# A change to a kernel

A Trainium2 kernel in raw Bass for eight cores. Each change is traced through the code before it is run; then its result is given, and at the end why.

## The inputs

From the reference program:

~~~python
D_MODEL = 2048
BATCH = 1
SEQ = 1024
DEPTH = 1
CHUNK = 64
N_MEM = 256
EPS = 1e-6
A_HEADS = 16
A_KV_HEADS = 2
A_HEAD_DIM = 64
WINDOW = 128
WINDOW_CHUNKS = WINDOW // CHUNK
A_WIDTH = A_HEADS * A_HEAD_DIM
B_HEADS = 4
B_HEAD_DIM = 128
B_WIDTH = B_HEADS * B_HEAD_DIM
IDX_HEADS = 4
IDX_DIM = 64
TOPK_MAX = 256
Q_BLOCK = 128
C_HEADS = 4
C_HEAD_DIM = 128
C_WIDTH = C_HEADS * C_HEAD_DIM
MIX_WIDTH = A_WIDTH + B_WIDTH + C_WIDTH
N_BUCKETS = 32
MAX_DISTANCE = 1024
N_BIAS_HEADS = A_HEADS + B_HEADS
SPLIT_SIZES = (A_WIDTH, A_KV_HEADS * A_HEAD_DIM, A_KV_HEADS * A_HEAD_DIM,
               B_WIDTH, B_WIDTH, B_WIDTH,
               IDX_HEADS * IDX_DIM, IDX_DIM, IDX_HEADS,
               C_WIDTH, MIX_WIDTH)
IN_WIDTH = sum(SPLIT_SIZES)
kernel_name = "hybrid_chunk_causal_swa_dsa_memory_block"
_drawn_inputs = setup_inputs
def setup_inputs(seed: int = 0) -> dict:
    key = jax.random.key(seed)
    ks = jax.random.split(key, 10)
    f32 = jnp.float32
    x = jax.random.normal(ks[0], (BATCH, SEQ, D_MODEL), f32)
    mem = jax.random.normal(ks[1], (BATCH, N_MEM, D_MODEL), f32)
    g_norm = 1.0 + 0.01 * jax.random.normal(ks[2], (DEPTH, D_MODEL), f32)
    w_in = jax.random.normal(ks[3], (DEPTH, D_MODEL, IN_WIDTH), f32) * D_MODEL ** -0.5
    sinks = jax.random.normal(ks[4], (DEPTH, A_HEADS), f32)
    rel_bias = 0.5 * jax.random.normal(ks[5], (N_BUCKETS, N_BIAS_HEADS), f32)
    g_mem = 1.0 + 0.01 * jax.random.normal(ks[6], (DEPTH, D_MODEL), f32)
    w_mem_kv = jax.random.normal(ks[7], (DEPTH, D_MODEL, 2 * C_WIDTH), f32) * D_MODEL ** -0.5
    w_out = jax.random.normal(ks[8], (DEPTH, MIX_WIDTH, D_MODEL), f32) * MIX_WIDTH ** -0.5
    g_final = 1.0 + 0.01 * jax.random.normal(ks[9], (D_MODEL,), f32)
    return {"x": x, "mem": mem, "g_norm": g_norm, "w_in": w_in, "sinks": sinks,
            "rel_bias": rel_bias, "g_mem": g_mem, "w_mem_kv": w_mem_kv,
            "w_out": w_out, "g_final": g_final}
def setup_inputs(seed=0):
    import zlib
    import numpy as np
    out = dict(_drawn_inputs(seed))
    spreads = {}
    factors = {'g_norm': 8.0, 'sinks': 8.0, 'g_mem': 8.0, 'g_final': 5.571}
    for name, (base, spread) in spreads.items():
        noise = np.random.default_rng([zlib.crc32(name.encode()), seed]).standard_normal(out[name].shape)
        drawn = base * np.exp(spread * noise) if base else spread * noise
        out[name] = __import__('jax').numpy.asarray(drawn.astype(out[name].dtype))
    for name, factor in factors.items():
        out[name] = (out[name] * factor).astype(out[name].dtype)
    return out
~~~

## The kernel

This version passes the check below. Parts that the changes do not touch are left out, as marked.

~~~python
import math
from contextlib import ExitStack
import concourse.bass as bass
from concourse import mybir
F32 = mybir.dt.float32
F32R = mybir.dt.float32r
BF16 = mybir.dt.bfloat16
F16 = mybir.dt.float16
I32 = mybir.dt.int32
ALU = mybir.AluOpType
ACT = mybir.ActivationFunctionType
AX = mybir.AxisListType
P = 128
CORES = 8
SEQ, D = 1024, 2048
KT = D // P
NB = SEQ // P
NMEM = 256
EPS = 1e-6
CHUNK = 64
NCHUNK = SEQ // CHUNK
TOPK = 256
ROUNDS = 32
NBUCKET, MAXDIST = 32, 1024
AH, BH, CH, IH = 16, 4, 4, 4
PAIRS = AH // 2
A_SCALE = 64 ** -0.5
BC_SCALE = 128 ** -0.5
IDX_SCALE = 64 ** -0.5
IW_SCALE = IH ** -0.5
MASKED = -3.0e38
BARRED = -1.0e38
C_AQ, C_AK, C_AV = 0, 1024, 1152
C_BQ, C_BK, C_BV = 1280, 1792, 2304
C_IQ, C_IK, C_IW = 2816, 3072, 3136
C_CQ, C_GATE = 3140, 3652
IQW = IH * CHUNK + IH
QW = IQW + 256 + 512
FIXED, FREE = 5, 3
SLOTS = 1 + FIXED + FREE
SLOT_PLACE = [0] + list(range(NB))
SLOT_COLS = SLOTS * P
GROUPS = [(0, P), (P, P * (1 + FIXED))] + [(P * (1 + FIXED + i), P * (2 + FIXED + i)) for i in range(FREE)]
def halves(core):
    low = [i <= core // 2 for i in range(1, FREE + 1)]
    blocks = list(range(FIXED)) + [i if low[i - 1] else FIXED + i - 1 - core // 2 for i in range(1, FREE + 1)]
    return low, blocks
OWN_TILES = 3 * KT + KT // 2
S_EARLY, S_INDEX = 6, 8
GROUP = [5, 5, 6, 5, 5, 6, 8, 8]
GROUP_END = [sum(GROUP[:g + 1]) for g in range(len(GROUP))]
T_A = [(m, half) for half in range(2) for m in range(PAIRS)]
T_C = [(m, half) for half in range(2) for m in range(12, 16)]
T_B = [(m, half) for half in range(2) for m in range(8, 12)]
T_ORDER = T_A + T_C + T_B
T_BETWEEN = 4
# ... lines 57 to 86 left out
PLAN = plan()
AT = {entry: n for n, entry in enumerate(PLAN)}
ENTRIES = len(PLAN)
NRAW, NW, NX, NXW, NRING, NMT = 5, 4, 3, 4, 12, 4
NSQ = 5
WARM = 10
WW = 1032
LOOK = 6
def tile_width(kind):
    return {"Q": QW, "IK": KT * CHUNK, "q": 512}.get(kind, 1024)
def has_tile(kind, i):
    return kind in ("Q", "q", "O", "MK", "U", "V", "T") or (kind == "IK" and i == 0)
TILES = [n for n, (kind, i) in enumerate(PLAN) if has_tile(kind, i)]
TILE = {n: t for t, n in enumerate(TILES)}
KIND = [PLAN[n][0] for n in TILES]
SPLIT = [kind not in ("q", "V") for kind in KIND]
IN_RING = [SPLIT[t] and KIND[t] != "IK" for t in range(len(TILES))]
LAST_USE = [n + 1 if PLAN[n][0] == "MK" else n for n in TILES]
RING_TILES = [t for t in range(len(TILES)) if IN_RING[t]]
RING = {t: r for r, t in enumerate(RING_TILES)}
SPLITS = [0]
for _t in range(len(TILES)):
    SPLITS.append(SPLITS[-1] + SPLIT[_t])
SPLIT_TILES = [t for t in range(len(TILES)) if SPLIT[t]]
def split_step(t):
    if KIND[t] == "IK":
        return AT["Q", KT - 3]
    r = RING[t]
    if r < NW - 1:
        return -1
    free = 0 if r < NW else LAST_USE[RING_TILES[r - NW]] + 1
    return max(free, TILES[t] - LOOK)
SPLIT_AT = {}
# ... lines 120 to 123 left out
CHOOSE_BESIDE = {0: (4,), 5: (1, 2, 4), 6: (1, 3, 5), 8: (1, 3, 5, 7)}
CHOOSE_AT = []
# ... lines 126 to 128 left out
BY_POOL = [KIND[t] == "O" and (split_step(t) in CHOOSE_AT or PLAN[split_step(t)][0] == "q" and split_step(t) > AT["O", 4])
           for t in range(len(TILES))]
AHEAD_AT = AT["S", S_EARLY - 2]
AHEAD = [TILE[AT["O", i]] for i in range(NRAW)]
POOL_LOWS, DVE_LOWS = [0], [0]
# ... lines 134 to 136 left out
TILE_FROM, W_TILES, X_TILES = {}, 0, 0
# ... lines 138 to 144 left out
M0, T0 = AT["MK", 0], AT["T", 0]
A_L_AT = [M0 + 4 * j for j in range(PAIRS)]
A_T_AT = [n + 3 for n in A_L_AT]
A_V_AT = [n + 5 for n in A_L_AT]
A_Y_AT = [n + 7 for n in A_L_AT]
C_L_AT = [T0 + 1, T0 + 4]
C_T_AT = [T0 + 4, T0 + 7]
C_V_AT = [T0 + 6, T0 + 11]
C_Y_AT = [T0 + 8, T0 + 13]
B_S_AT = [T0 + 2, T0 + 5]
B_P_AT = [T0 + 10, T0 + 11, T0 + 12, T0 + 13, T0 + 14]
CQ_AT = M0 + 1
KZ_AT, AQ_AT = AT["O", 52], AT["O", 54]
SCORE_AT = [AT["q", S_EARLY + 1], AT["S", S_EARLY], AT["q", S_EARLY + 2], AT["S", S_EARLY + 1]]
SUMS_AT = AT["q", S_INDEX]
TURN_AT = [AT["O", 0], AT["O", 1]]
W_AT = AT["O", 2]
CHOSEN_AT = [M0 + 2 + 2 * i for i in range(8)]
STEP_DONE = [6 + 3 * r for r in range(ROUNDS)]
NARROWED = STEP_DONE[-1]
CONSTS = 96
MASK_MOVE_AT = AT["MK", 10]
BIAS_AT = AT["MV", 12]
PIECES = 2 * (NMEM // P)
PIECE = D // 2
PIECE_AT = [AT["O", i] for i in (2, 8, 14, 20)]
PIECE_WAIT = 5
MEM_RSTD_AT = AT["O", 28]
MEM_TURN_AT = AT["O", 36]
TA_BUILD_AT, TB_BUILD_AT = AT["q", S_INDEX], AT["S", S_INDEX - 1]
TA_AT = [AT["O", i] for i in (18, 22, 26, 30)]
TA_MASK_AT = [n + 6 for n in TA_AT]
TB_AT = AT["O", 36]
GATE_AT = [AT["O", 33], AT["O", 49]]
SILU_AT = [AT["O", 36], AT["O", 50]]
PAIR_END = [AT["O", KT * (p + 1) - 1] + 1 for p in range(3)] + [M0]
KST_AT = AT["O", 12]
RES_AT = [AT["T", 7], AT["T", 9]]
GF_AT = [AT["U", 4], AT["U", 6]]
RECS_AT = AT["U", 2]
ST_AT = AT["O", GROUP_END[-1]]
ST_ACT = (4, 5, 8)
QUERY_AFTER_MEM = 15
B_EXP_AT, B_SUM_AT = B_S_AT[1] + 2, B_S_AT[1] + 4
B_Y_AT = AT["T", len(T_A) + len(T_C) - 1]
U_PLACES = ((0, 1, 2, 3), (4, 5, 6, 7))
LINE_AT = [AT["Q", 4], AT["Q", 12]]
BQ_AT, IQ_AT, OWN_SCALED_AT = AT["q", 0], AT["IK", 3], AT["IK", 0]
BQ_COPY_AT, IQ_COPY_AT = AT["IK", 1], AT["IK", 2]
V_ASK = {AT["U", 2 * p + 5]: p for p in range(6)}
V_ASK.update({AT["T", len(T_A) + T_BETWEEN + p - 6]: p for p in (6, 7)})
X_LEAD = 3
LINE_STORE_AT = AT["IK", 3]
LINE_L, LINE_H, LINE_F, LINE_A = 0, 192, 896, 1472
LINE = 1792
A_ROW, B_ROW, B_ROWS_AT, QB = LINE - LINE_A, 1536, 16 * (LINE - LINE_A), 4
LINE_STORES, TABLE_BUILDS = 1 + BH, 1 + len(GROUPS)
END_HALF = [AT["T", T_ORDER.index((11, half))] for half in range(2)]
FINAL = [(0, 512, 4), (512, 1024, 5), (1024, 1536, 2), (1536, 1792, 3), (1792, 2048, 3)]
EARLY = 2
FINAL_AT = [END_HALF[0] + 1, END_HALF[0] + 2]
class Semaphores:
    def __init__(self, sem):
# ... lines 208 to 254 left out
        self.q_low = sem("q_low")
        self.ikT_act = sem("ikT_act")
        self.ikT_dve = sem("ikT_dve")
        self.idx_ready = sem("idx_ready")
        self.relu_ready = sem("relu_ready")
        self.idx_added = sem("idx_added")
        self.w_scaled = sem("w_scaled")
        self.w_masked = sem("w_masked")
        self.narrowed = sem("narrowed")
        self.sel_done = sem("sel_done")
        self.mask_moved = sem("mask_moved")
        self.mask_max = sem("mask_max")
        self.tbm_ready = sem("tbm_ready")
        self.own_evac = sem("own_evac")
        self.gate_tanh = sem("gate_tanh")
        self.sg_ready = sem("sg_ready")
        self.st_evA = sem("st_evA")
        self.st_evD = sem("st_evD")
        self.zeroed = sem("zeroed")
# ... lines 274 to 277 left out
        self.aq_turned = sem("aq_turned")
# ... lines 279 to 345 left out
def turned_at(m):
    return m + 1 if m < 8 else m - 3 if m >= 12 else m + 5
def y_bank_cols(m):
    a = P * (m - 8) if 8 <= m < 12 else 256 + P * (m % 2)
    return slice(a, a + P)
def hybrid_layer(nc, xT, xwT, x_rows, x_own, memT, mem_rows, gains, w_stream, sinks, rel_bias, one_hot, picks_in, free_in, g_final,
                 mask_b, mask_a, out):
    ctx = ExitStack()
    with ctx:
        line_dram = nc.dram_tensor("line_dram", (B_ROWS_AT + BH * QB * B_ROW,), F32, kind="Internal").ap()
        ta_dram = nc.dram_tensor("ta_dram", (AH, CHUNK, 256), F32, kind="Internal").ap()
        tb_dram = nc.dram_tensor("tb_dram", (BH * QB, CHUNK // QB, SLOT_COLS), F32, kind="Internal").ap()
        KB = 1024
        end = [(nc.sbuf_base + 31) // 32 * 32]
        def at(name, shape, dt, offset):
            return nc.alloc_sbuf_tensor_at(name, shape, dt, offset=offset)
        def take(nbytes):
            end[0] += nbytes
            return end[0] - nbytes
        WH, WL = take(NW * 4 * WW), take(NW * 4 * WW)
# ... lines 366 to 368 left out
        NATIVE = take(4 * KB)
        wk_raw = at("wk_raw", [P, 2, 512], F32, NATIVE)
        wv_even = at("wv_even", [P, 1024], F32, NATIVE)
        OWN_HI, OWN_LO = take(8 * KB), take(8 * KB)
# ... lines 373 to 376 left out
        RH, RL = take(NRING * 4 * KB), take(NRING * 4 * KB)
# ... lines 378 to 393 left out
        TB = at("TB", [P, 2, SLOT_COLS], F32, RH + 16 * KB)
# ... lines 395 to 402 left out
        TA = at("TA", [P, AH, 256], F32, RL + 16 * KB)
        SB = at("SB", [P, 2, SLOT_COLS], F32, RL + 16 * KB)
        UT = at("UT", [P, 2, 2, 512], F32, RL + 25 * KB)
        ST = at("ST", [P, SLOTS, 256], F32, RL + 32 * KB)
        SA = at("SA", [P, 2, 2, 257], F32, RL + 41 * KB)
        y = at("y", [P, 4, P], F32, RL + 41 * KB + 4128)
        A = take(9 * KB)
# ... lines 410 to 412 left out
        PT = at("PT", [P, 2, 512], F32, A)
        cqT = at("cqT", [P, CH, P], F32, A + 4 * KB)
        B = take(12 * KB)
# ... lines 416 to 423 left out
        C = take(8 * KB)
# ... lines 425 to 429 left out
        XS = take(4 * KB)
# ... lines 431 to 434 left out
        F = take(8 * KB)
# ... lines 436 to 440 left out
        upto = at("upto", [P, SEQ], F16, F + 2 * KB)
        msk = at("msk", [P, SLOT_COLS], F32, F)
        swapped = at("swapped", [P, FREE * P], F32, F + 4608)
        bqT = at("bqT", [P, BH, P], F32, take(2 * KB))
        iqT = at("iqT", [P, IH, P], F32, take(2 * KB))
        W = at("W", [P, SEQ], F32, take(4 * KB))
# ... lines 447 to 449 left out
        def small(name, n, dt=F32, parts=P):
            return at(name, [parts, n], dt, take((4 * n + 31) // 32 * 32))
# ... lines 452 to 465 left out
        count, quota, facing, cut, short = (picked[:, i:i + 1] for i in range(5))
# ... lines 467 to 476 left out
        banks = [ctx.enter_context(nc.psum_tensor(f"bank{i}", [P, n, 512], F32)) for i, n in enumerate((3, 2, 1, 2))]
# ... lines 478 to 480 left out
        s = Semaphores(lambda n: ctx.enter_context(nc.semaphore(n)))
        block = ctx.enter_context(nc.Block())
        def raw_of(t, a, z):
            return w_raw[:, SPLITS[t] % NRAW, a:z]
        def loaded(t):
            i = PLAN[TILES[t]][1]
            if KIND[t] == "q":
                return s.n_loaded[i % 2], 16 * (i // 2 + 1)
            if KIND[t] == "V":
                return s.n_loaded[i % 2], 16 * (KT // 2 + i // 2 + 1)
            return s.w_loaded[SPLITS[t] % NRAW], 16 * (SPLITS[t] // NRAW + 1)
        def ring_of(t):
            return RING[t] % NW
        def chunks(t, n):
            return t.rearrange("p (c k) -> p c k", c=n)
        def by_half(t, side):
            return t.rearrange("p (j s q) -> p j s q", j=4, s=2)[:, :, side, :]
        def keys_of(k, place):
            return [t[:, k % NRING, P * place:P * place + P] for t in (hn_hi, hn_lo)]
        @block.sync
        def _(sp):
            def tile(t):
# ... lines 503 to 508 left out
                if KIND[t] == "q":
                    k = PLAN[TILES[t]][1]
                    if k >= 2:
                        sp.wait_ge(s.w_used, AT["q", k - 2] + 1)
                    sp.dma_start(wk_raw[:, k % 2, :], src).then_inc(sem, 16)
                elif KIND[t] == "V":
                    p = PLAN[TILES[t]][1]
# ... lines 516 to 519 left out
                    else:
                        sp.wait_ge(s.cq_turned, 1)
                        sp.wait_ge(s.sq_done, PIECES)
                    sp.dma_start((wv_even, wv_odd)[p % 2][:, :], src).then_inc(sem, 16)
                else:
                    if SPLITS[t] >= NRAW:
# ... lines 526 to 528 left out
                        else:
                            sp.wait_ge(s.w_low_dve, DVE_LOWS[gone + 1])
                    sp.dma_start(raw_of(t, 0, w), src).then_inc(sem, 16)
            def xw_tile(k):
                if k >= NXW:
                    sp.wait_ge(s.xw_low, 2 * (k - NXW) + 2)
                    sp.wait_ge(s.wsq_done, k - NXW + 1)
                sp.dma_start(xw_raw[:, k % NXW, :], xwT[k]).then_inc(s.xw_loaded[k % NXW], 16)
            def x_tile(k):
                if k >= NX:
                    sp.wait_ge(s.x_low, k - NX + 1)
                    sp.wait_ge(s.xsq_done, k - NX + 1)
                sp.dma_start(x_raw[:, k % NX, :], xT[k]).then_inc(s.x_loaded[k % NX], 16)
            def along_line(first, *steps):
                return bass.AP(line_dram.tensor, line_dram.offset + first, [list(step) for step in steps])
            for n, (kind, i) in enumerate(PLAN):
# ... lines 545 to 581 left out
                if n in TA_AT:
# ... lines 583 to 587 left out
                    for rows, cols, first in ((slice(0, CHUNK), slice(0, 256), 0), (slice(CHUNK, P), slice(0, P), 0),
                                              (slice(CHUNK, P), slice(P, 256), CHUNK)):
                        src = ta_dram[heads, :, first:first + cols.stop - cols.start].rearrange("h p k -> p h k")
                        sp.dma_start(TA[rows, heads, cols], src).then_inc(s.ta_loaded[c], 16)
                if n == TB_AT:
                    for hp in range(2):
                        src = tb_dram[2 * QB * hp:2 * QB * hp + 2 * QB].rearrange("r q k -> (r q) k")
                        sp.dma_start(TB[:, hp, :], src).then_inc(s.tb_loaded, 16)
                if kind == "MK":
                    if i == 0:
                        sp.wait_ge(s.w_used, AT["S", 11] + 1)
                    if i >= NMT:
                        sp.wait_ge(s.memT_low, i - NMT + 1)
                    sp.dma_start(memT_raw[:, i % NMT, :], memT[i]).then_inc(s.memT_loaded[i % NMT], 16)
                if n == MASK_MOVE_AT:
                    sp.wait_ge(s.sel_done, 2)
                    sp.wait_ge(s.sg_ready, 2)
                    sp.wait_ge(s.aq_turned, 2)
                    L, H = slice(0, CHUNK), slice(CHUNK, P)
                    for dst, src in ((msk[L, 0:P], W[L, 0:P]), (msk[H, 0:P], W[L, 0:P]),
                                     (msk[L, P:P * (1 + FIXED)], W[H, 0:P * FIXED]), (msk[H, P:P * (1 + FIXED)], W[H, 0:P * FIXED]),
                                     (swapped[L, :], W[H, P * FIXED:SEQ]), (swapped[H, :], W[L, P * FIXED:SEQ])):
                        sp.dma_start(dst, src).then_inc(s.mask_moved, 16)
                if n in RES_AT:
                    c = RES_AT.index(n)
                    if c == 0:
                        sp.wait_ge(s.w_used, AT["MV", KT - 1] + 1)
                    cols = slice(1024 * c, 1024 * c + 1024)
                    sp.dma_start(h_res[:, cols], x_own[:, cols]).then_inc(s.xres_loaded, 16)
                if n in GF_AT:
                    c = GF_AT.index(n)
                    if c == 0:
# ... lines 620 to 635 left out
        def _(pool):
# ... lines 637 to 641 left out
            def low(t):
                pool.wait_ge(s.w_high, SPLITS[t + 1])
                pool.wait_ge(s.w_low_dve, DVE_LOWS[t])
                w = tile_width(KIND[t])
                pool.tensor_tensor(w_lo[:, ring_of(t), 0:w], raw_of(t, 0, w), w_hi[:, ring_of(t), 0:w].bitcast(F32), ALU.subtract)\
                    .then_inc(s.w_low, 1)
            for n in range(ENTRIES):
# ... lines 649 to 658 left out
                if n == BIAS_AT:
                    pool.wait_ge(s.mask_max, 1)
                    pool.wait_ge(s.tb_loaded, 32)
                    for hp in range(2):
                        pool.tensor_tensor(TB[:, hp, :], TB[:, hp, :], msk[:, :], ALU.add).then_inc(s.tbm_ready, 1)
        @block.scalar
        def _(act):
            def xw_high(k):
                act.wait_ge(s.xw_loaded[k % NXW], 16 * (k // NXW) + 16)
                g = gT[:, k:k + 1]
                act.activation(own_hi[:, k, :], xw_raw[:, k % NXW, 0:P], ACT.Copy, scale=g).then_inc(s.xw_high, 1)
                act.activation(win_hi[:, k, :], xw_raw[:, k % NXW, P:384], ACT.Copy, scale=g).then_inc(s.xw_high, 1)
            def xw_square(k):
                if k >= NSQ:
                    act.wait_ge(s.w_used, AT["Q", k - NSQ] + 1)
                act.activation(wsq[:, k % NSQ, :], xw_raw[:, k % NXW, :], ACT.Square).then_inc(s.wsq_done, 1)
            def x_high(k):
                act.wait_ge(s.x_loaded[k % NX], 16 * (k // NX) + 16)
                if k == 6:
                    act.wait_ge(s.line_done, 2)
                if k == 8:
                    act.wait_ge(s.w_used, AT["Q", KT - 1] + 1)
                if k == 11:
                    act.wait_ge(s.q_turned, 1)
                    act.wait_ge(s.iq_turned, 1)
                if k >= NRING:
                    act.wait_ge(s.w_used, AT["S", k - NRING] + 1)
                act.activation(hn_hi[:, k % NRING, :], x_raw[:, k % NX, :], ACT.Copy, scale=gT[:, k:k + 1]).then_inc(s.x_high, 1)
            def x_square(k):
                if k >= 3:
                    act.wait_ge(s.xsq_added, k - 2)
                dst = xsq_sum[:, :] if k == 0 else xsq[:, k % 2, :]
                act.activation(dst, x_raw[:, k % NX, :], ACT.Square).then_inc(s.xsq_done, 1)
            def high(t):
                act.wait_ge(*loaded(t))
                w = tile_width(KIND[t])
                if KIND[t] == "IK":
                    act.activation(ikw[:, :, 0, :], chunks(raw_of(t, 0, w), KT), ACT.Copy).then_inc(s.w_high, 1)
                    return
                if RING[t] >= NW:
                    act.wait_ge(s.w_used, LAST_USE[RING_TILES[RING[t] - NW]] + 1)
                act.activation(w_hi[:, ring_of(t), 0:w], raw_of(t, 0, w), ACT.Copy).then_inc(s.w_high, 1)
            def mem_high(k):
                act.wait_ge(s.memT_loaded[k % NMT], 16 * (k // NMT) + 16)
                if k >= NMT:
                    act.wait_ge(s.w_used, AT["MV", k - NMT] + 1)
                act.activation(memT_hi[:, k % NMT, :], memT_raw[:, k % NMT, :], ACT.Copy, scale=gT[:, KT + k:KT + k + 1])\
                   .then_inc(s.memT_high, 1)
            def split(n):
                for t in SPLIT_AT.get(n, []):
                    high(t)
                    if KIND[t] == "MK":
                        mem_high(PLAN[TILES[t]][1])
            def q_high(k):
                act.wait_ge(s.w_used, AT["q", k] + 1)
                if k == 0:
                    act.wait_ge(s.xw_low, 2 * KT)
                if k >= 2:
                    act.wait_ge(s.w_used, AT["S", k - 2] + 1)
                act.activation(q_hi[:, k % 2, :], bank[5], ACT.Copy).then_inc(s.q_high, 1)
            def y_high(m):
                act.wait_ge(s.y_turned, turned_at(m))
                if m == 0:
                    act.wait_ge(s.w_used, AT["O", OWN_TILES - 1] + 1)
                act.activation(yT_hi[:, m, :], bank[7][:, y_bank_cols(m)], ACT.Copy).then_inc(s.y_high, 1)
            def square_out(i):
                a, z = FINAL[i][0:2]
                act.wait_ge(s.h_ready, i + 1)
                act.activation(fin_junk[:, a:z], h_res[:, a:z], ACT.Square, accum_out=fssq[:, i:i + 1]).then_inc(s.sq_out, 1)
# ... lines 728 to 738 left out
            for n, (kind, i) in enumerate(PLAN):
# ... lines 740 to 768 left out
                if n == OWN_SCALED_AT:
                    act.wait_ge(s.wrstd_ready, 2)
                    act.wait_ge(s.w_used, AT["Q", KT - 1] + 1)
                    act.activation(bq[:, :], bank[1], ACT.Copy, scale=rs[:, 2:3]).then_inc(s.bq_ready, 1)
                    for r in range(2):
                        act.activation(iq_dup[:, :, r, :], chunks(bank[0][:, 0:IH * CHUNK], IH), ACT.Copy, scale=rs[:, 0:1])
                    act.activation(iw[:, :], bank[0][:, IH * CHUNK:IQW], ACT.Copy, scale=rs[:, 1:2]).then_inc(s.iq_ready, 1)
                if n == IQ_COPY_AT:
                    act.wait_ge(s.iq_turned, 1)
                    act.activation(iqT[:, :, :].rearrange("p h t -> p (h t)"), bank[2], ACT.Copy).then_inc(s.iqT_ready, 1)
                if n == SCORE_AT[0] - 1:
                    act.wait_ge(s.w_used, AT["IK", KT - 1] + 1)
                    act.activation(ikT[:, 512:SEQ], bank[7], ACT.Copy).then_inc(s.ikT_act, 1)
                if n == SUMS_AT:
                    act.wait_ge(s.ms_done, 1)
# ... lines 784 to 829 left out
                for p in range(4):
                    if n == PAIR_END[p]:
                        act.wait_ge(s.w_used, n)
                        if p == 0:
                            act.activation(aq[:, :], own_banks, ACT.Copy, scale=rs[:, 0:1]).then_inc(s.own_evac, 1)
                        elif p < 3:
                            act.activation(gsc[:, 1024 * (p - 1):1024 * p], own_banks, ACT.Copy, scale=rs[:, 3:4]).then_inc(s.own_evac, 1)
                        else:
                            act.activation(cq[:, :], bank[7], ACT.Copy, scale=rs[:, 2:3]).then_inc(s.own_evac, 1)
                for c in range(2):
                    if n == GATE_AT[c]:
                        act.wait_ge(s.own_evac, 2 + c)
                        if c == 1:
                            act.wait_ge(s.sg_ready, 1)
                        act.activation(etmp[:, :], gsc[:, 1024 * c:1024 * c + 1024], ACT.Tanh).then_inc(s.gate_tanh, 1)
                if n in TA_MASK_AT:
                    c = TA_MASK_AT.index(n)
                    act.wait_ge(s.ta_loaded[c], 48)
                    act.wait_ge(s.const_loaded, CONSTS)
                    for j in range(4):
                        v = TA[:, 4 * c:4 * c + 4, CHUNK * j:CHUNK * j + CHUNK]
                        last = act.activation(v, v, ACT.Identity, bias=maska[:, j:j + 1])
                    last.then_inc(s.ta_masked, 1)
                if n == ST_AT:
                    act.wait_ge(s.w_used, AT["S", KT - 1] + 1)
                    act.activation(ST[:, 0:2, :].rearrange("p a b -> p (a b)"), bank[0], ACT.Copy, scale=rstd[:, 0:1]).then_inc(s.st_evA, 1)
                    for slot in ST_ACT:
                        place = SLOT_PLACE[slot]
                        act.activation(ST[:, slot, :], bank[slot // 2][:, 256 * (slot % 2):256 * (slot % 2) + 256], ACT.Copy,
                                       scale=rstd[:, place:place + 1]).then_inc(s.st_evA, 1)
                if n == KZ_AT:
                    for g in range(3):
                        act.wait_ge(s.kz_turned, g + 1)
                        act.activation(kz_hi[:, :, g, :], chunks(bank[4 + g], 2), ACT.Copy).then_inc(s.kz_high, 1)
                if n == AQ_AT:
                    for i2 in range(2):
                        act.wait_ge(s.aq_turned, i2 + 1)
                        act.wait_ge(s.mrb_turned, 1)
                        act.wait_ge(s.zeroed, 3)
# ... lines 869 to 906 left out
                if n == T0:
                    act.wait_ge(s.w_used, T0)
                    for t in range(2):
                        act.activation(mv[:, t, :], bank[2 + t], ACT.Copy, scale=mrstd[:, t:t + 1]).then_inc(s.mv_ready, 1)
                if n == B_EXP_AT:
                    act.wait_ge(s.b_pick, 4)
# ... lines 913 to 919 left out
                for r in range(len(B_P_AT)):
                    if n == B_P_AT[r]:
# ... lines 922 to 926 left out
                        for slot in range(2 * r, min(2 * r + 2, SLOTS)) if r > 0 else ():
                            place = SLOT_PLACE[slot]
                            act.activation(PTB_hi[:, slot, :], bank[r % 2][:, 256 * (slot % 2):256 * (slot % 2) + 256], ACT.Copy,
                                           scale=rstd[:, place:place + 1]).then_inc(s.p_high, 1)
                if n > 0 and PLAN[n - 1][0] == "U" and PLAN[n - 1][1] % 2 == 1:
                    p = PLAN[n - 1][1] // 2
# ... lines 933 to 935 left out
                    act.activation(UT[:, p % 2, 0, :].rearrange("p (h s q) -> p s h q", h=BH, s=2),
                                   bank[0].rearrange("p (s h q) -> p s h q", h=BH, s=2), ACT.Copy, scale=gT[:, 2 * p:2 * p + 1]).then_inc(s.u_evA, 1)
                if n == B_Y_AT:
                    act.wait_ge(s.y_turned, KT)
# ... lines 940 to 953 left out
            for q in range(2):
                cols = slice(512 * q, 512 * q + 512)
                act.activation(out_s[:, cols], out_s[:, cols], ACT.Copy, scale=fin[:, 2:3]).then_inc(s.fin_act, 1)
        @block.vector
        def _(dve):
            def carry():
                dve.memset(pace[:, :], 0.0)
            def xw_low(k):
                dve.wait_ge(s.xw_high, 2 * k + 2)
                g = gT[:, k:k + 1]
                dve.scalar_tensor_tensor(out=own_lo[:, k, :], in0=xw_raw[:, k % NXW, 0:P], scalar=g, in1=own_hi[:, k, :].bitcast(F32),
                                         op0=ALU.mult, op1=ALU.subtract).then_inc(s.xw_low, 1)
                dve.scalar_tensor_tensor(out=win_lo[:, k, :], in0=xw_raw[:, k % NXW, P:384], scalar=g, in1=win_hi[:, k, :].bitcast(F32),
                                         op0=ALU.mult, op1=ALU.subtract).then_inc(s.xw_low, 1)
            def x_low(k):
                dve.wait_ge(s.x_high, k + 1)
                if k == 6:
                    dve.wait_ge(s.line_stored, 16 * LINE_STORES)
                dve.scalar_tensor_tensor(out=hn_lo[:, k % NRING, :], in0=x_raw[:, k % NX, :], scalar=gT[:, k:k + 1],
                                         in1=hn_hi[:, k % NRING, :].bitcast(F32), op0=ALU.mult, op1=ALU.subtract).then_inc(s.x_low, 1)
            def x_add(k):
                dve.wait_ge(s.xsq_done, k + 1)
                if k >= 2:
                    dve.wait_ge(s.xsq_added, k - 1)
                dve.tensor_tensor(xsq_sum[:, :], xsq_sum[:, :], xsq[:, k % 2, :], ALU.add).then_inc(s.xsq_added, 1)
            def low(t):
                dve.wait_ge(s.w_high, SPLITS[t + 1])
                w = tile_width(KIND[t])
                if KIND[t] == "IK":
                    dst, hi, raw = ikw[:, :, 1, :], ikw[:, :, 0, :], chunks(raw_of(t, 0, w), KT)
                else:
                    dst, hi, raw = w_lo[:, ring_of(t), 0:w], w_hi[:, ring_of(t), 0:w], raw_of(t, 0, w)
                dve.tensor_tensor(dst, raw, hi.bitcast(F32), ALU.subtract).then_inc(s.w_low_dve, 1)
            def mem_low(k):
                dve.wait_ge(s.memT_high, k + 1)
                dve.scalar_tensor_tensor(out=memT_lo[:, k % NMT, :], in0=memT_raw[:, k % NMT, :], scalar=gT[:, KT + k:KT + k + 1],
                                         in1=memT_hi[:, k % NMT, :].bitcast(F32), op0=ALU.mult, op1=ALU.subtract).then_inc(s.memT_low, 1)
            def split(n):
                for t in SPLIT_AT.get(n, []):
                    if not BY_POOL[t]:
                        low(t)
                    if KIND[t] == "MK":
                        mem_low(PLAN[TILES[t]][1])
            def refine(r, m, fix, sem, done):
                dve.wait_ge(sem, done + 1)
                dve.tensor_tensor(fix, r, r, ALU.mult).then_inc(sem, 1)
                dve.wait_ge(sem, done + 2)
                carry()
                dve.scalar_tensor_tensor(out=fix, in0=fix, scalar=-0.5, in1=m, op0=ALU.mult, op1=ALU.mult).then_inc(sem, 1)
                dve.wait_ge(sem, done + 3)
                carry()
            def inverse_root(r, root, m, fix, rooted, sem, ready):
                dve.wait_ge(rooted, 1)
                dve.reciprocal(r, root).then_inc(sem, 1)
                refine(r, m, fix, sem, 0)
                dve.scalar_tensor_tensor(out=r, in0=fix, scalar=1.5, in1=r, op0=ALU.add, op1=ALU.mult).then_inc(ready, 1)
                dve.wait_ge(ready, 1)
            barred = maskb[:, :].rearrange("p (c o) -> p c o", o=1).to_broadcast([P, NCHUNK, CHUNK])
            def choose(r):
                if r == 0:
                    dve.wait_ge(s.w_masked, 1)
                    dve.tensor_scalar(count_junk[:, :], W[:, :], 0.0, 0.0, ALU.is_ge, ALU.add, accum_out=count).then_inc(s.narrowed, 1)
                    dve.wait_ge(s.narrowed, 1)
                    dve.tensor_scalar(short, count, TOPK - 0.5, 2.0, ALU.is_ge, ALU.mult).then_inc(s.narrowed, 1)
                    dve.wait_ge(s.narrowed, 2)
                    dve.tensor_scalar(facing, short, -1.0, None, ALU.add).then_inc(s.narrowed, 1)
                    dve.tensor_scalar(quota, short, TOPK - SEQ / 2 - 0.5, SEQ - TOPK + 0.5, ALU.mult, ALU.add).then_inc(s.narrowed, 1)
                    dve.wait_ge(s.narrowed, 4)
                    carry()
                    dve.tensor_scalar(W[:, :], W[:, :], facing, None, ALU.mult).then_inc(s.narrowed, 1)
                    dve.memset(cand[:, 1:2], 1 << (ROUNDS - 2)).then_inc(s.narrowed, 1)
                    return
                now, then = cand[:, r % 2:r % 2 + 1], cand[:, 1 - r % 2:2 - r % 2]
                bit = 1 << (ROUNDS - 1 - r)
                dve.wait_ge(s.narrowed, STEP_DONE[r - 1])
                carry()
                dve.tensor_scalar(count_junk[:, :], W[:, :], now.bitcast(F32), 0.0, ALU.is_ge, ALU.add, accum_out=count).then_inc(s.narrowed, 1)
                dve.wait_ge(s.narrowed, STEP_DONE[r] - 2)
                dve.tensor_scalar(drop, count, quota, float(bit), ALU.is_lt, ALU.mult).then_inc(s.narrowed, 1)
                dve.wait_ge(s.narrowed, STEP_DONE[r] - 1)
                carry()
                dve.tensor_scalar(then, now, bit >> 1, drop, ALU.bitwise_xor, ALU.bitwise_xor).then_inc(s.narrowed, 1)
            def chosen(i):
                dve.wait_ge(s.narrowed, NARROWED + (0, 2, 3, 5, 6, 7, 8, 8)[i])
                if i == 0:
                    carry()
                    dve.tensor_scalar(cut, cand[:, ROUNDS % 2:ROUNDS % 2 + 1].bitcast(F32), facing, None, ALU.mult).then_inc(s.narrowed, 1)
                    dve.tensor_scalar(W[:, :], W[:, :], facing, None, ALU.mult).then_inc(s.narrowed, 1)
                elif i == 1:
                    dve.tensor_scalar(tied[:, :], W[:, :], cut, 0.0, ALU.is_gt, ALU.add, accum_out=count).then_inc(s.narrowed, 1)
                elif i == 2:
                    dve.tensor_scalar(short, count, -1.0, TOPK + 0.5, ALU.mult, ALU.add).then_inc(s.narrowed, 1)
                    dve.tensor_scalar(tied[:, :], W[:, :], cut, None, ALU.is_equal).then_inc(s.narrowed, 1)
                elif i == 3:
                    dve.tensor_tensor_scan(upto[:, :], tied[:, :], tied[:, :], 0.0, ALU.add, ALU.max).then_inc(s.narrowed, 1)
                elif i == 4:
                    dve.scalar_tensor_tensor(out=upto[:, :], in0=upto[:, :], scalar=short, in1=tied[:, :], op0=ALU.is_lt,
                                             op1=ALU.mult).then_inc(s.narrowed, 1)
                elif i == 5:
                    dve.scalar_tensor_tensor(out=W[:, :], in0=W[:, :], scalar=cut, in1=upto[:, :], op0=ALU.is_gt,
                                             op1=ALU.max).then_inc(s.narrowed, 1)
                elif i == 6:
                    dve.tensor_scalar(W[:, :], W[:, :], 0.5, MASKED, ALU.is_lt, ALU.mult).then_inc(s.sel_done, 1)
                else:
                    dve.wait_ge(s.sel_done, 1)
                    dve.tensor_tensor(chunks(W[:, :], NCHUNK), chunks(W[:, :], NCHUNK), barred, ALU.min).then_inc(s.sel_done, 1)
            def q_low(k):
                dve.wait_ge(s.q_high, k + 1)
                dve.tensor_tensor(q_lo[:, k % 2, :], bank[5], q_hi[:, k % 2, :].bitcast(F32), ALU.subtract).then_inc(s.q_low, 1)
            def negated(h, count, ready, at_least, done):
                dve.wait_ge(ready, at_least)
                dve.tensor_scalar(neg[:, h:h + count], mx[:, h:h + count], -1.0, None, ALU.mult).then_inc(done, 1)
            def y_low(m, highs):
                dve.wait_ge(s.y_high, highs)
                dve.tensor_tensor(yT_lo[:, m, :], bank[7][:, y_bank_cols(m)], yT_hi[:, m, :].bitcast(F32), ALU.subtract).then_inc(s.y_low, 1)
            def gated(m, slot, cols, src, scale, last):
                ins = dve.scalar_tensor_tensor(out=y[:, slot, cols], in0=src, scalar=scale, in1=gsc[:, P * m + cols.start:P * m + cols.stop],
                                               op0=ALU.mult, op1=ALU.mult)
                if last:
                    ins.then_inc(s.y_done, 1)
            def residual(c):
                a, z, b = FINAL[c]
                if c < 2:
                    dve.wait_ge(s.w_used, END_HALF[0] + 1)
                elif c == 2:
                    dve.wait_ge(s.half_done, 1)
                else:
                    dve.wait_ge(s.w_used, ENTRIES)
                dve.wait_ge(s.xres_loaded, 32)
                dve.tensor_tensor(h_res[:, a:z], bank[b][:, a % 512:a % 512 + z - a], h_res[:, a:z], ALU.add).then_inc(s.h_ready, 1)
# ... lines 1084 to 1087 left out
            for n, (kind, i) in enumerate(PLAN):
# ... lines 1089 to 1136 left out
                if n == W_AT:
# ... lines 1138 to 1141 left out
                    dve.wait_ge(s.const_loaded, CONSTS)
                    dve.tensor_tensor(chunks(W[:, :], NCHUNK), chunks(W[:, :], NCHUNK), barred, ALU.add).then_inc(s.w_masked, 1)
                if n == MEM_RSTD_AT:
                    dve.wait_ge(s.sq_done, PIECES)
# ... lines 1146 to 1152 left out
                for c in range(2):
                    if n == SILU_AT[c]:
                        g = gsc[:, 1024 * c:1024 * c + 1024]
                        dve.wait_ge(s.gate_tanh, c + 1)
                        dve.scalar_tensor_tensor(out=g, in0=etmp[:, :], scalar=1.0, in1=g, op0=ALU.add, op1=ALU.mult).then_inc(s.sg_ready, 1)
                if n == ST_AT:
                    dve.wait_ge(s.w_used, AT["S", KT - 1] + 1)
                    for slot in range(2, SLOTS):
                        if slot not in ST_ACT:
                            place = SLOT_PLACE[slot]
                            dve.tensor_scalar(ST[:, slot, :], bank[slot // 2][:, 256 * (slot % 2):256 * (slot % 2) + 256],
                                              rstd[:, place:place + 1], None, ALU.mult).then_inc(s.st_evD, 1)
                if n == KZ_AT:
                    for g in range(3):
# ... lines 1167 to 1188 left out
                for j in range(PAIRS):
                    if n == A_V_AT[j]:
# ... lines 1191 to 1194 left out
                        if j == 0:
                            dve.wait_ge(s.sg_ready, 2)
                        dve.wait_ge(s.a_out, j + 1)
                        dve.wait_ge(s.a_rec, j + 1)
# ... lines 1199 to 1232 left out
                for c in range(2):
                    if n == C_L_AT[c]:
                        h = AH + 2 * c
                        dve.wait_ge(s.c_logits, c + 1)
                        dve.tensor_reduce(mx[:, h:h + 2], chunks(bank[3], 2), AX.X, ALU.max).then_inc(s.c_smax, 1)
                        negated(h, 2, s.c_smax, c + 1, s.c_neg)
                if n == BIAS_AT:
                    dve.wait_ge(s.mask_moved, 96)
                    dve.tensor_tensor(msk[:, P * (1 + FIXED):SLOT_COLS], W[:, P * FIXED:SEQ], swapped[:, :], ALU.max).then_inc(s.mask_max, 1)
                for hp in range(2):
                    if n == B_S_AT[hp]:
# ... lines 1244 to 1250 left out
                if n == B_S_AT[1]:
# ... lines 1252 to 1255 left out
                    dve.wait_ge(s.b_cand, 2)
                    dve.tensor_reduce(bm[:, :], mcand[:, :, :, :].rearrange("p a b c -> p (a b) c"), AX.X, ALU.max).then_inc(s.b_max, 1)
                    dve.wait_ge(s.b_max, 1)
                    dve.tensor_scalar(bn[:, :], bm[:, :], -1.0, None, ALU.mult).then_inc(s.b_neg, 1)
                    dve.wait_ge(s.b_neg, 1)
                    carry()
                    for hp in range(2):
                        dve.tensor_scalar(nv[:, hp, :], picks[:, 0, :], bn[:, hp:hp + 1], None, ALU.mult).then_inc(s.b_pick, 1)
                    dve.wait_ge(s.b_pick, 2)
                    for hp in range(2):
# ... lines 1266 to 1332 left out
            def three(dsts, hi, lo, rhs_hi, rhs_lo, start, stop):
                for d, r in zip(dsts, rhs_hi):
                    pe.matmul(d, hi, r, start=start, stop=False)
                for d, r in zip(dsts, rhs_lo):
                    pe.matmul(d, hi, r, start=False, stop=False)
                for d, r in zip(dsts, rhs_hi):
                    last = pe.matmul(d, lo, r, start=False, stop=stop)
                return last
            def split_ready(t):
                if BY_POOL[t]:
                    pe.wait_ge(s.w_low, POOL_LOWS[t + 1])
                else:
                    pe.wait_ge(s.w_low_dve, DVE_LOWS[t + 1])
            def parts(t, a, z):
                return [w[:, ring_of(t), a:z] for w in (w_hi, w_lo)]
            def turn(dst, srcs, done):
                for c, src in enumerate(srcs):
                    last = pe.transpose(dst[:, P * c:P * c + P], src, ident[:, :])
                last.then_inc(done, 1)
            def y_turn(ms):
                pe.wait_ge(s.y_done, turned_at(ms[-1]))
                for m in ms:
                    slot = m - 8 if 8 <= m < 12 else m % 2
                    last = pe.transpose(bank[7][:, y_bank_cols(m)], y[:, slot, :], ident[:, :])
                last.then_inc(s.y_turned, len(ms))
# ... lines 1358 to 1375 left out
            def index_keys(k):
                pe.wait_ge(s.x_low, k + 1)
                if k == 0:
                    pe.wait_ge(s.line_ready, 2)
                w = ikw[:, k, :, :].rearrange("p a b -> p (a b)")
                for part, t in enumerate((hn_hi, hn_lo)):
                    for f in range(2):
                        last = pe.matmul(bank[6 + f], w, t[:, k % NRING, 512 * f:512 * f + 512], start=k == 0 and part == 0,
                                         stop=k == KT - 1 and part == 1)
                return last
# ... lines 1386 to 1436 left out
            def memory_keys(t, k):
                split_ready(t)
                pe.wait_ge(s.memT_low, k + 1)
                if k == 0:
                    pe.wait_ge(s.st_evA, 1 + len(ST_ACT))
                    pe.wait_ge(s.st_evD, SLOTS - 2 - len(ST_ACT))
                mem = memT_hi[:, k % NMT, :], memT_lo[:, k % NMT, :]
                for h in range(CH):
                    hi, lo = parts(t, P * h, P * h + P)
                    dst = bank[h // 2][:, NMEM * (h % 2):NMEM * (h % 2) + NMEM]
                    last = three([dst], hi, lo, [mem[0]], [mem[1]], k == 0 and h % 2 == 0, k == KT - 1 and h % 2 == 1)
                return last
            def memory_values(t, k):
                hi, lo = parts(t, 512, 1024)
                for b in range(2):
                    rows = [m[:, k % NMT, P * b:P * b + P] for m in (memT_hi, memT_lo)]
                    last = three([bank[2 + b]], *rows, [hi], [lo], k == 0, k == KT - 1)
                return last
# ... lines 1455 to 1477 left out
            def sparse_values(t, p):
                pe.wait_ge(*loaded(t))
                pe.wait_ge(s.u_evA, p + 1)
                pe.wait_ge(s.u_evD, p + 1)
                for c in range(2):
                    rows = UT[:, p % 2, c, :]
                    for h in range(BH):
                        last = pe.matmul(bank[6][:, P * h:P * h + P], rows[:, P * h:P * h + P], (wv_even, wv_odd)[p % 2][:, 512 * c + P * h:512 * c + P * h + P],
                                         start=p == 0 and c == 0 and h == 0, stop=p == 7 and c == 1 and h == BH - 1)
                return last
# ... lines 1488 to 1625 left out
                        def keys(c):
                            return [[t[:, g, c, :].rearrange("p (e t) -> p e t", e=2)] for t in (kz_hi, kz_lo)]
# ... lines 1628 to 1691 left out
def own_order(core):
    import numpy as np
    return np.concatenate([CHUNK * c + np.arange(CHUNK) for c in (core, NCHUNK - 1 - core)])
def ROWS_OF(core):
    return own_order(core)
# ... lines 1697 to 1726 left out
def bucket(rel):
    half, exact = NBUCKET // 2, NBUCKET // 4
    n = abs(rel)
    if n < exact:
        b = n
    else:
        b = min(half - 1, exact + int(math.log(n / exact) / math.log(MAXDIST / exact) * (half - exact)))
    return b + (half if rel > 0 else 0)
# ... lines 1735 to 1765 left out
def build_program(nc):
    def given(name, shape, dt=F32):
        return nc.dram_tensor(name, shape, dt, kind="ExternalInput").ap()
# ... lines 1769 to 1784 left out
    out = nc.dram_tensor("out_rows", (P, D), F32, kind="ExternalOutput").ap()
# ... lines 1786 to 1827 left out
~~~

## The check

Each version is built for the chip and then run in the instruction-level simulator with its race detector on. The run must end, and the outputs must be finite and agree with the reference within bounds. A version can fail by a data race, a semaphore race, a deadlock, NaN or inf, wrong values, a read of memory that it has not written, or a refusal by the build. The simulator fills memory that was never written with NaN and refuses most reads of bytes that still belong to an earlier tile. The race detector takes semaphore waits and drains, with what follows from them, as order. Queue order serves between TensorE's matmuls and transposes, except in the row-tile case below; on another engine it does not order a compute instruction's write after an earlier compute instruction's read, whatever the distance. It also counts as data races, when nothing orders them, two engines on one PSUM bank and 32-partition quadrant, reads included; two matmuls from different row tiles of one tiling mode into one bank and quadrant; and two Pool instructions in which different Q7 cores both read or both write the same 16 partitions, the cores being counted from each operand's start partition. A wait on an engine's compute instruction covers its earlier compute instructions. Most reads of SBUF or PSUM bytes last written under another tensor's name are refused, padding included.

## Change 1, to the kernel above

~~~diff
--- before.py
+++ after.py
@@ -159,12 +159,13 @@
 SUMS_AT = AT["q", S_INDEX]
 TURN_AT = [AT["O", 0], AT["O", 1]]
 W_AT = AT["O", 2]
-CHOSEN_AT = [M0 + 2 + 2 * i for i in range(8)]
+CHOSEN_AT = [AT["O", 50] + 1, M0 + 2, M0 + 6, M0 + 10, M0 + 14, M0 + 18]
+UNTURN_AT, BAR_AT = AT["O", 50], M0 + 20
 STEP_DONE = [6 + 3 * r for r in range(ROUNDS)]
 NARROWED = STEP_DONE[-1]
 CONSTS = 96
-MASK_MOVE_AT = AT["MK", 10]
-BIAS_AT = AT["MV", 12]
+MASK_MOVE_AT = AT["MK", 11]
+BIAS_AT = AT["MV", 13]
 PIECES = 2 * (NMEM // P)
 PIECE = D // 2
 PIECE_AT = [AT["O", i] for i in (2, 8, 14, 20)]
@@ -261,6 +262,7 @@
         self.w_scaled = sem("w_scaled")
         self.w_masked = sem("w_masked")
         self.narrowed = sem("narrowed")
+        self.unturned = sem("unturned")
         self.sel_done = sem("sel_done")
         self.mask_moved = sem("mask_moved")
         self.mask_max = sem("mask_max")
@@ -850,6 +852,12 @@
                         v = TA[:, 4 * c:4 * c + 4, CHUNK * j:CHUNK * j + CHUNK]
                         last = act.activation(v, v, ACT.Identity, bias=maska[:, j:j + 1])
                     last.then_inc(s.ta_masked, 1)
+                if n == UNTURN_AT:
+                    act.wait_ge(s.narrowed, NARROWED)
+                    act.activation(W[:, :], W[:, :], ACT.Copy, scale=facing).then_inc(s.unturned, 1)
+                if n == BAR_AT:
+                    act.wait_ge(s.narrowed, NARROWED + 9)
+                    act.activation(W[:, :], W[:, :], ACT.Copy, scale=MASKED).then_inc(s.sel_done, 2)
                 if n == ST_AT:
                     act.wait_ge(s.w_used, AT["S", KT - 1] + 1)
                     act.activation(ST[:, 0:2, :].rearrange("p a b -> p (a b)"), bank[0], ACT.Copy, scale=rstd[:, 0:1]).then_inc(s.st_evA, 1)
@@ -1034,29 +1042,31 @@
                 carry()
                 dve.tensor_scalar(then, now, bit >> 1, drop, ALU.bitwise_xor, ALU.bitwise_xor).then_inc(s.narrowed, 1)
             def chosen(i):
-                dve.wait_ge(s.narrowed, NARROWED + (0, 2, 3, 5, 6, 7, 8, 8)[i])
                 if i == 0:
+                    dve.wait_ge(s.narrowed, NARROWED)
                     carry()
                     dve.tensor_scalar(cut, cand[:, ROUNDS % 2:ROUNDS % 2 + 1].bitcast(F32), facing, None, ALU.mult).then_inc(s.narrowed, 1)
-                    dve.tensor_scalar(W[:, :], W[:, :], facing, None, ALU.mult).then_inc(s.narrowed, 1)
                 elif i == 1:
+                    dve.wait_ge(s.narrowed, NARROWED + 1)
+                    dve.wait_ge(s.unturned, 1)
                     dve.tensor_scalar(tied[:, :], W[:, :], cut, 0.0, ALU.is_gt, ALU.add, accum_out=count).then_inc(s.narrowed, 1)
                 elif i == 2:
+                    dve.wait_ge(s.narrowed, NARROWED + 2)
                     dve.tensor_scalar(short, count, -1.0, TOPK + 0.5, ALU.mult, ALU.add).then_inc(s.narrowed, 1)
                     dve.tensor_scalar(tied[:, :], W[:, :], cut, None, ALU.is_equal).then_inc(s.narrowed, 1)
+                    dve.tensor_scalar(quota, cut, BARRED / 2, None, ALU.is_gt).then_inc(s.narrowed, 1)
                 elif i == 3:
+                    dve.wait_ge(s.narrowed, NARROWED + 5)
+                    dve.tensor_tensor(short, short, quota, ALU.mult).then_inc(s.narrowed, 1)
                     dve.tensor_tensor_scan(upto[:, :], tied[:, :], tied[:, :], 0.0, ALU.add, ALU.max).then_inc(s.narrowed, 1)
                 elif i == 4:
+                    dve.wait_ge(s.narrowed, NARROWED + 7)
                     dve.scalar_tensor_tensor(out=upto[:, :], in0=upto[:, :], scalar=short, in1=tied[:, :], op0=ALU.is_lt,
                                              op1=ALU.mult).then_inc(s.narrowed, 1)
-                elif i == 5:
-                    dve.scalar_tensor_tensor(out=W[:, :], in0=W[:, :], scalar=cut, in1=upto[:, :], op0=ALU.is_gt,
-                                             op1=ALU.max).then_inc(s.narrowed, 1)
-                elif i == 6:
-                    dve.tensor_scalar(W[:, :], W[:, :], 0.5, MASKED, ALU.is_lt, ALU.mult).then_inc(s.sel_done, 1)
                 else:
-                    dve.wait_ge(s.sel_done, 1)
-                    dve.tensor_tensor(chunks(W[:, :], NCHUNK), chunks(W[:, :], NCHUNK), barred, ALU.min).then_inc(s.sel_done, 1)
+                    dve.wait_ge(s.narrowed, NARROWED + 8)
+                    dve.scalar_tensor_tensor(out=W[:, :], in0=W[:, :], scalar=cut, in1=upto[:, :], op0=ALU.is_le,
+                                             op1=ALU.is_gt).then_inc(s.narrowed, 1)
             def q_low(k):
                 dve.wait_ge(s.q_high, k + 1)
                 dve.tensor_tensor(q_lo[:, k % 2, :], bank[5], q_hi[:, k % 2, :].bitcast(F32), ALU.subtract).then_inc(s.q_low, 1)
~~~

### Trace

1. The hunks, in order.
 - Constants: `CHOSEN_AT` shrinks from 8 places to 6 (O50+1, M0+2, +6, +10, +14, +18). `UNTURN_AT = AT["O", 50]` and `BAR_AT = M0 + 20` are new. `MASK_MOVE_AT` goes from MK10 to MK11, `BIAS_AT` from MV12 to MV13.
 - Semaphores: `unturned` is added.
 - Scalar queue: it multiplies W by `facing` (+1 on `unturned`) at UNTURN_AT, and by `MASKED` (+2 on `sel_done`) at BAR_AT.
 - Vector queue: `chosen` loses its W turn, its final masking and its min with `barred`. It gains `quota` as a flag, `short * quota`, and a combined `is_le`/`is_gt`. Buffers: W, tied, upto and columns of `picked`.

2. Do the `narrowed` counts fit? `choose(0)` gives 6 and each later round 3, so NARROWED = 6 + 93 = 99. chosen(0) makes it 100. chosen(1) waits 100 and makes 101. chosen(2) waits 101 and adds three, 104. chosen(3) waits 104 and makes 106. chosen(4) waits 106 and makes 107. chosen(5) waits 107 and makes 108. The Scalar queue waits NARROWED + 9 = 108. All counts agree.

3. Are the values right? The search gives the 256th largest score as `cut`: the limit is 255.5 for facing +1 and 768.5 for facing -1. A barred score is -1e38, since an ordinary score is absorbed at that size.
 - With cut above -5e37, `quota` is 1 and `short` stays 256.5 - count. Barred keys are below cut and are not tied.
 - With cut = -1e38, `quota` is 0 and `short` is 0. `upto < 0` is never true, so no barred key is taken.
 - The last operation gives (W <= cut) > upto, which is 1 exactly for the unselected. Multiplied by -3e38 this is -3e38, or -0.0 for a selected key, which is harmless in the max and the add.
 The dropped min with `barred` is therefore replaced.

4. Are the new operands legal and ordered? `scale=facing` is a per-partition pointer, which the Trainium skill's ScalarE page allows; `scale=MASKED` is an immediate. `facing` is written by round 0 and covered by the wait for 99. Round 31's read of W is covered by that same wait, and chosen(1) waits `unturned` 1 before reading W. chosen(5) overwrites W after 107, which covers the Vector reads. The bar step follows 108. `quota` is overwritten after 101, past its last reader in round 31. `short` is written in chosen(3) after 104 and read as a scalar after 106. No race appears.

5. Does tied, first written at M0+2 and no longer M0+4, hit an older tenant? The lines placing tied and etmp are left out. The second SILU at O50 precedes chosen(0) at O50+1 on the Vector queue, and chosen(1) waits for chosen(0)'s increment. A wait on an engine's compute instruction covers its earlier compute instructions, so that reader is ordered. The later DMA into msk follows `sel_done`, which follows 108 and so the last read of upto. The exact places of the rounds (CHOOSE_AT) and the loop that calls `chosen` are left out and are not guessed at.

6. Can the Sync queue's wait be met? At MASK_MOVE_AT it runs `sp.wait_ge(s.sel_done, 2)`. The only increment left is the Scalar queue's `.then_inc(s.sel_done, 2)` at n = BAR_AT = M0+20. The Scalar queue must therefore get through entries up to M0+19 while Sync stands at MK11. `LAST_USE` for MK is n + 1, and `memory_values` takes the same weight tile, so MK k is at M0+2k and MV k at M0+2k+1. A_L_AT with its step of 4 for 8 pairs fits 32 entries. MK11 is M0+22.

7. Which memory tiles has Sync issued by then? `if kind == "MK": ... sp.dma_start(memT_raw[:, i % NMT, :], memT[i])` issues memT[i] at Sync's own entry MK i. That block stands before `if n == MASK_MOVE_AT`, so at M0+22 memT[0] to memT[11] are issued. memT[12] belongs to M0+24, behind the `sel_done` wait.

8. When does the Scalar queue need memT[12]? `split_step` for MK12: its entry is M0+24, minus LOOK 6 gives M0+18. The ring tile four earlier is MK8, last used at M0+17, so free = M0+18. The step is M0+18. `split(n)` calls `high(t)` and then `mem_high(12)`, whose first line is `act.wait_ge(s.memT_loaded[k % NMT], 16 * (k // NMT) + 16)`: slot 0, value 64. Loads 0, 4 and 8 give only 48. The fourth load is memT[12].

9. Could the place of `split(n)` inside the iteration save it? The call line is left out. By the printed step it falls in iteration M0+18, and the bar step is in iteration M0+20, two iterations later. Either order inside one iteration leaves `mem_high(12)` ahead of the bar step. The Scalar queue is in order, so the activation with `MASKED` cannot be passed forward.

10. Does the same reasoning wrongly condemn the old code? There the last chosen step was on the Vector queue at M0+16, and Sync waited at M0+20 with memT[10] issued. The Vector queue needed memT[10] at M0+14. memT[11] is needed at M0+16, the same iteration as chosen(7), so the old code works if chosen precedes split there. It had exactly no slack. The new producer is four entries later and the Sync wait only two later, so that slack is gone. The two accounts agree.

11. Is there another path for memT[12]? The printed Sync code has one memT load, at its own MK entry. Sync waits block the queue that issues them, and DMA engines do not wait on semaphores by themselves. The cycle is: Sync at M0+22 waits `sel_done`; Scalar at M0+18 waits memT_loaded[0] ≥ 64; that load is behind Sync's wait. The Vector queue stops as well, at `mem_low(12)` on memT_high 13, and TensorE runs dry at MK12.

12. Weighing. Counts, values and orderings of the W chain hold. The riskiest of them, the Scalar queue's write of W, is closed by the waits on 99, `unturned` and 108. The cycle of step 11 depends on no timing and is met on every schedule, if the left-out SPLIT_AT lines use `split_step` as printed. The forecast is a deadlock near memory tile 12.

Verdict before the run: it deadlocks (chance of passing: 7 in 100).

### Result

The version deadlocked.

~~~text
DeadlockException: Deadlock detected!
simulate(): machine quiescent with 9 timeline(s) still parked — deadlock:
  Core 0: ACT waits for SP, SP waits for ACT.
  Core 0: ACT is stuck at I-1415 (EventSemaphore, just before kernel.py:702): w_loaded0 (Sem237) is 272 and must be >= 288. SP I-514 (DMACopy, kernel.py:533) would add 16, but comes 7 instructions after I-506, where SP is stuck; 10 more instructions would add to it.
  Core 0: SP is stuck at I-506 (EventSemaphore, just before kernel.py:612): sel_done (Sem157) is 0 and must be >= 2. ACT I-1426 (Activation, kernel.py:860) would add 2, but comes 8 instructions after I-1415, where ACT is stuck.
  Core 0: PE is stuck at I-4623 (EventSemaphore, just before kernel.py:1596): a_copied (Sem188) is 4 and must be >= 5. ACT I-1424 (Activation, kernel.py:893) would add 1, but comes 6 instructions after I-1415, where ACT is stuck; 3 more instructions would add to it.
  Core 0: DVE is stuck at I-2446 (TensorTensor, kernel.py:994): w_high (Sem135) is 85 and must be >= 86. ACT I-1416 (Activation, kernel.py:702) would add 1, but comes 1 instruction after I-1415, where ACT is stuck; 51 more instructions would add to it.
  Core 0: PL is stuck at I-772 (EventSemaphore, just before kernel.py:665): mask_max (Sem159) is 0 and must be >= 1. DVE I-2502 (TensorTensor, kernel.py:1251) would add 1, but comes 36 instructions 
~~~

## Trying a fix

Step 11 found the cycle. The message's first blocked load is MK12's raw weight: ACT at `high(t)` has w_loaded0 272 of 288, and SP I-514 is behind I-506, where sel_done is 0 of 2. DVE's w_high 85 of 86 follows; the PL line is cut.

~~~diff
--- before.py
+++ after.py
@@ -165,5 +165,5 @@
 NARROWED = STEP_DONE[-1]
 CONSTS = 96
-MASK_MOVE_AT = AT["MK", 11]
+MASK_MOVE_AT = AT["MK", 13]
 BIAS_AT = AT["MV", 13]
 PIECES = 2 * (NMEM // P)
~~~

At MK13 Sync has issued memT[13], and likely the raw tile too, before the wait. That is all the Scalar queue needs through M0+20, wherever `split(n)` stands, and it covers Vector's last `chosen`. `BIAS_AT` at MV13 is still one entry later. The move keeps its waits, and no count changes. The left-out weight-load schedule and a race hidden behind the deadlock remain the risks, the smaller part of the weight. Chance of passing: 85 in 100.

The patched version passed the check.

The run confirms that the deadlock is gone and that nothing behind it fails; the patched version was not run on a chip. The patch cures the fault. The mask copies now stand two memory tiles later in the Sync queue. `BIAS_AT` is one entry after the move in the patched version, where it stood five entries after it before. The raw tile's place rested on left-out lines, and the pass agrees. Whether MK12 would do was not tried.

## Why change 1 failed

A queue's wait must not hold back a load that the awaited producer's queue needs first. The rule comes from the code and the message. Before the change the Vector queue produced `sel_done` at M0+14 and M0+16, before tile 12's split at M0+18. The first memory tile that Sync's wait at MK10 held back there was memT[11], split at M0+16 by the printed step; that version passes, so the last `chosen` must come before that split, in lines that are left out. The Trainium skill's DMA page puts a DMA's semaphore wait on the issuing sequencer, so a chip would hang too (not run).

The trace in hindsight. The forecast was right. Steps 6 to 8 decided it: a producer on the Scalar queue behind a load that Sync's wait holds back.

Step 11 is false in three links:
- "Scalar at M0+18 waits memT_loaded[0] ≥ 64": it stops earlier, in `high(t)`, at `w_loaded[0]` ≥ 288. Step 8 passed over that wait.
- "at `mem_low(12)` on memT_high 13": Vector stops in `low(t)`, on `w_high` ≥ 86.
- "TensorE runs dry at MK12": it waits for `a_copied` ≥ 5, with 4 there.

The memT[12] block is also real but would be reached second. Steps 6 to 9 rested on the left-out `plan` and split lines, and step 10 on an unseen order; the result settles that tile 12's wait precedes the bar step. The patched version moves Sync's wait behind the load of memT[13] and passes.

To carry over. When a semaphore's last increment moves to another queue, list the loads that queue needs before the increment. Check that none is issued behind the wait for that semaphore, weight tiles as well as activations.
